# A change to a kernel

A Trainium2 kernel in Tile. Each change is traced through the code before it is run; then its result is given, and at the end why.

## The inputs

From the reference program:

~~~python
D_MODEL = 1024
BATCH = 1
SEQ = 1024
DEPTH = 1
LRU_HEADS = 16
LRU_HEAD_DIM = 64
D_LRU = LRU_HEADS * LRU_HEAD_DIM
SC_GROUPS = 8
SC_GROUP_DIM = 64
D_SC = SC_GROUPS * SC_GROUP_DIM
D_MIX = D_LRU + D_SC
D_IN = 2 * D_LRU + 3 * D_SC
LRU_CONV_WIDTH = 4
SC_CONV_WIDTH = 3
RG_C = 8.0
D_FF = 3 * D_MODEL
FFN_CONV_WIDTH = 3
EPS = 1e-6
MLA_HEADS = 4
QK_NOPE_DIM = 128
QK_ROPE_DIM = 64
QK_DIM = QK_NOPE_DIM + QK_ROPE_DIM
V_HEAD_DIM = 128
Q_LORA_RANK = 512
KV_LORA_RANK = 256
MLA_WIDTH = MLA_HEADS * V_HEAD_DIM
ROPE_THETA = 10000.0
Q_BLOCK = 128
POOL_WINDOWS = (2, 4, 8, 16)
POOL_GROUPS = len(POOL_WINDOWS)
POOL_WIDTH = D_MODEL - MLA_WIDTH
POOL_GROUP_DIM = POOL_WIDTH // POOL_GROUPS
MIX_WIDTH = MLA_WIDTH + POOL_WIDTH
IN_SPLITS = (Q_LORA_RANK, KV_LORA_RANK, QK_ROPE_DIM, MLA_WIDTH, POOL_WIDTH, POOL_WIDTH)
IN_WIDTH = sum(IN_SPLITS)
RMS_EPS = 1e-6
LN_EPS = 1e-5
_drawn_inputs = setup_inputs
def setup_inputs(seed=0):
    out = dict(first_inputs(seed))
    for name, value in second_inputs(seed + 1).items():
        if name != "x":
            out[name + "_2"] = value
    return out
def setup_inputs(seed=0):
    import zlib
    import numpy as np
    out = dict(_drawn_inputs(seed))
    spreads = {}
    factors = {'norm1_g': 3.446,
     'lru_ba': 8.0,
     'lru_bx': 8.0,
     'norm2_g': 5.073,
     'final_g': 2.819,
     'q_norm_g_2': 8.0,
     'kv_norm_g_2': 8.0,
     'pool_scale_2': 3.38,
     'ln_b_2': 2.869}
    for name, (base, spread) in spreads.items():
        noise = np.random.default_rng([zlib.crc32(name.encode()), seed]).standard_normal(out[name].shape)
        drawn = base * np.exp(spread * noise) if base else spread * noise
        out[name] = __import__('jax').numpy.asarray(drawn.astype(out[name].dtype))
    for name, factor in factors.items():
        out[name] = (out[name] * factor).astype(out[name].dtype)
    return out
~~~

## The kernel

This version passes the check below.

~~~python
import math
from contextlib import ExitStack
import numpy as np
import concourse.bass as bass
import concourse.tile as tile
from concourse import mybir
from concourse._compat import with_exitstack
F32 = mybir.dt.float32
F32R = mybir.dt.float32r
BF16 = mybir.dt.bfloat16
I32 = mybir.dt.int32
AF = mybir.ActivationFunctionType
ALU = mybir.AluOpType
ADD, SUB, MUL, MAX = ALU.add, ALU.subtract, ALU.mult, ALU.max
PSUM = bass.MemoryType.PSUM
DRAM = bass.MemoryType.DRAM
P = 128
S = 1024
D = 1024
NT = 8
NU = 35
LEAD = 3
RMS_EPS = 1e-6
LN_EPS = 1e-5
RG_C = 8.0
ALPHA = 2.0 ** 0.25
QK_SCALE = 192.0 ** -0.5
N_CST = 160
def shape_constants():
    c = np.zeros((P, N_CST), np.float32)
    c[:, 0:P] = np.eye(P, dtype=np.float32)
    f = (np.float64(10000.0) ** (-(np.arange(32) / 32))).astype(np.float32)
    c[:, P] = np.tile(f, 4)
    c[:, 130:146] = 1.0 / np.arange(1, 17, dtype=np.float32)
    return c
def turn_parts(e):
    x = (2.0 ** e / (2 * math.pi)) % 1.0
    parts = []
    for s in (12, 24, 36):
        q = round(x * 2.0 ** s) / 2.0 ** s
        parts.append(q)
        x -= q
    return parts
@with_exitstack
def kernel_body(ctx: ExitStack, tc: tile.TileContext, I, out, dumps=None):
    nc = tc.nc
    V, A, G, PE, SY = nc.vector, nc.scalar, nc.gpsimd, nc.tensor, nc.sync
    up = ctx.enter_context(tc.tile_pool(name="up", bufs=1))
    cp = ctx.enter_context(tc.tile_pool(name="cp", bufs=1))
    pp = ctx.enter_context(tc.tile_pool(name="pp", bufs=1, space=PSUM))
    dp = ctx.enter_context(tc.tile_pool(name="dp", bufs=1, space=DRAM))
    count = [0]
    def U(nm, dt=F32, shape=(P, 1024)):
        count[0] += 1
        return up.tile(list(shape), dt, name=f"{nm}_{count[0]}", tag="U", bufs=NU)
    def HT(nm, dt=F32R):
        count[0] += 1
        return up.tile([P, 8, 512], dt, name=f"{nm}_{count[0]}", tag="H", bufs=4)
    def PS(nm):
        count[0] += 1
        return pp.tile([P, 1024], F32, name=f"{nm}_{count[0]}", tag="ps", bufs=4)
    def small(nm, w, bufs=1, dt=F32):
        count[0] += 1
        return cp.tile([P, w], dt, name=f"{nm}_{count[0]}", tag=nm, bufs=bufs)
    def f(ap):
        return ap.bitcast(F32)
    def dump(nm, ap):
        if dumps and nm in dumps:
            nc.gpsimd.dma_start(dumps[nm], ap)
    def split(src, nm, shape=(P, 1024)):
        hi = U(nm + "h", F32R, shape)
        lo = U(nm + "l", F32R, shape)
        A.copy(hi, src)
        V.tensor_tensor(lo, src, f(hi), SUB)
        return hi, lo
    def products(ps, terms):
        n = len(terms)
        for j, (l, r) in enumerate(terms):
            PE.matmul(ps, lhsT=l, rhs=r, start=(j == 0), stop=(j == n - 1))
    def three(l, r, li, ri):
        return [(l[0][li], r[0][ri]), (l[0][li], r[1][ri]), (l[1][li], r[0][ri])]
    cst = cp.tile([P, N_CST], F32, name="cst")
    ident = cst[:, 0:P]
    freq = cst[:, P:P + 1]
    ones = cp.tile([P, P], F32, name="ones")
    eps = cp.tile([P, 4], F32, name="eps")
    vec = cp.tile([P, 96], F32, name="vec")
    fvec = cp.tile([P, 144], F32, name="fvec")
    sp8 = cp.tile([P, 8], F32, name="sp8")
    nsp8 = cp.tile([P, 8], F32, name="nsp8")
    X = []
    for t in range(NT):
        X.append(U(f"x{t}"))
    def g_bcast(ap, nm):
        t = U(nm)
        SY.dma_start(t, ap.partition_broadcast(P))
        return t
    A.dma_start(cst, I["cst"])
    V.memset(ones, 1.0)
    V.memset(eps[:, 0:1], RMS_EPS)
    V.memset(eps[:, 1:2], LN_EPS)
    rows = U("rows", F32, (P, 8, P))
    def vec_load():
        r_lru = I["lru_conv_w"][0].rearrange("j (c p) -> (j c) p", p=P)
        SY.dma_start(rows[0:32, 0, :], r_lru)
        for j, nm in enumerate(("lru_conv_b", "lru_ba", "lru_bx", "lru_lambda")):
            SY.dma_start(rows[32 + 8 * j:40 + 8 * j, 0, :], I[nm][0].rearrange("(c p) -> c p", p=P))
        SY.dma_start(rows[64:76, 0, :], I["sc_conv_w"][0].rearrange("j (c p) -> (j c) p", p=P))
        SY.dma_start(rows[76:80, 0, :], I["q_norm_g_2"].rearrange("(c p) -> c p", p=P))
        SY.dma_start(rows[80:82, 0, :], I["kv_norm_g_2"].rearrange("(c p) -> c p", p=P))
        SY.dma_start(rows[82:86, 0, :], I["pool_scale_2"].rearrange("(c p) -> c p", p=P))
        r_ffn = I["ffn_conv_w"][0].rearrange("j (c p) -> (j c) p", p=P)
        SY.dma_start(rows[0:72, 1, :], r_ffn[0:72, :])
        SY.dma_start(rows[0:72, 2, :], r_ffn[72:144, :])
    def vec_setup():
        ps = PS("vecps")
        PE.transpose(ps[:, 0:86], rows[0:86, 0, :], ident[0:86, 0:86])
        PE.transpose(ps[:, 128:200], rows[0:72, 1, :], ident[0:72, 0:72])
        PE.transpose(ps[:, 256:328], rows[0:72, 2, :], ident[0:72, 0:72])
        A.copy(vec[:, 0:86], ps[:, 0:86])
        A.copy(fvec[:, 0:72], ps[:, 128:200])
        A.copy(fvec[:, 72:144], ps[:, 256:328])
        lam = vec[:, 56:64]
        t = [small(f"spt{j}", 8) for j in range(5)]
        V.tensor_scalar(t[0], lam, -1.0, None, MUL)
        V.tensor_tensor(t[1], lam, t[0], MAX)
        A.activation(t[2], t[1], AF.Exp, scale=-1.0)
        V.tensor_scalar(t[1], t[2], 2.0, None, ADD)
        V.reciprocal(t[3], t[1])
        V.tensor_tensor(t[2], t[2], t[3], MUL)
        V.tensor_tensor(t[3], t[2], t[2], MUL)
        V.tensor_scalar(t[4], t[3], 1.0 / 15.0, None, MUL)
        for d in (13.0, 11.0, 9.0, 7.0, 5.0, 3.0):
            V.scalar_tensor_tensor(t[4], t[4], 1.0 / d, t[3], ADD, MUL)
        V.scalar_tensor_tensor(t[4], t[4], 1.0, t[2], ADD, MUL)
        V.tensor_scalar(t[4], t[4], 2.0, None, MUL)
        V.scalar_tensor_tensor(t[4], t[0], 0.0, t[4], MAX, ADD)
        V.tensor_scalar(sp8, t[4], RG_C, None, MUL)
        V.tensor_scalar(nsp8, t[4], -RG_C, None, MUL)
    def lw(j, c):
        k = j * 8 + c
        return vec[:, k:k + 1]
    def vcol(k):
        return vec[:, k:k + 1]
    def fw(j, fi):
        k = j * 48 + fi
        return fvec[:, k:k + 1]
    due = {}
    step = [0]
    def post(delay, fn):
        due.setdefault(step[0] + delay, []).append(fn)
    class Chunk:
        def __init__(self, load, cut, body):
            self.load, self.cut, self.body = load, cut, body
    def w_cols(ap, c0, nm):
        st = {}
        def load():
            st["raw"] = U(nm, F32, (P, 8, P))
            SY.dma_start(st["raw"], ap[:, c0:c0 + P].rearrange("(k p) c -> p k c", p=P))
        def cut():
            st["w"] = split(st.pop("raw"), nm, (P, 8, P))
        return st, load, cut
    def w_rows(ap, r0s, nm):
        st = {}
        def load():
            st["raw"] = []
            for r0 in r0s:
                t = U(nm)
                SY.dma_start(t, ap[r0:r0 + P, :])
                st["raw"].append(t)
        def cut():
            st["w"] = [split(t, nm) for t in st.pop("raw")]
        return st, load, cut
    H = [[None, None], [None, None]]
    def mm_cols(ps, w, n):
        terms = []
        for k in range(8):
            ix = (slice(None), k, slice(None))
            terms += three(w, (H[0][n], H[1][n]), ix, ix)
        products(ps[:, n * 512:(n + 1) * 512], terms)
    def col_chunk(ap, c0, nm, after, load=None):
        st, ld, cut = w_cols(ap, c0, nm)
        if load is not None:
            ld = lambda: load(st)
        def body(items):
            for it in items:
                it()
            ps = PS(nm)
            mm_cols(ps, st["w"], 0)
            mm_cols(ps, st["w"], 1)
            after(ps)
        ch = Chunk(ld, cut, body)
        ch.st, ch.after, ch.nm = st, after, nm
        return ch
    def mm_rows(ps, y, w, t):
        terms = [[], []]
        for n in range(2):
            li = (slice(None), slice(t * P, (t + 1) * P))
            ri = (slice(None), slice(n * 512, (n + 1) * 512))
            for e in range(len(y)):
                terms[n] += three(y[e], w[e], li, ri)
            products(ps[:, n * 512:(n + 1) * 512], terms[n])
    def add_x(t, ps):
        V.tensor_tensor(X[t], X[t], ps, ADD)
    def row_chunk(ap, r0s, nm, get_y, take):
        st, ld, cut = w_rows(ap, r0s, nm)
        def body(items):
            y = get_y()
            todo = list(items)
            for t in range(NT):
                ps = PS(nm)
                mm_rows(ps, y, st["w"], t)
                take(t, ps)
                if todo:
                    todo.pop(0)()
            for it in todo:
                it()
        ch = Chunk(ld, cut, body)
        ch.st, ch.get_y, ch.nm = st, get_y, nm
        return ch
    def rsqrt_col(v, out, tmp):
        A.activation(tmp[:, 0:1], v, AF.Sqrt)
        V.reciprocal(out, tmp[:, 0:1])
        V.tensor_tensor(tmp[:, 1:2], out, v, MUL)
        V.scalar_tensor_tensor(tmp[:, 1:2], tmp[:, 1:2], -0.5, out, MUL, MUL)
        V.scalar_tensor_tensor(out, tmp[:, 1:2], 1.5, out, ADD, MUL)
    class Norm:
        def __init__(self, gB, inplace):
            self.gB, self.inplace, self.st = gB, inplace, {}
            for a in range(2):
                for n in range(2):
                    H[a][n] = HT(f"H{a}{n}")
        def a(self, t):
            xn = U("xn")
            ss = small("ss", 4, 4)
            self.st[t] = (xn, ss)
            A.activation(xn, X[t], AF.Square, accum_out=ss[:, 0:1])
            A.activation(ss[:, 1:2], ss[:, 0:1], AF.Sqrt, scale=1.0 / D, bias=eps[:, 0:1])
            V.reciprocal(ss[:, 2:3], ss[:, 1:2])
        def b(self, t):
            xn, ss = self.st[t]
            inv, tmp, v = ss[:, 2:3], ss[:, 3:4], ss[:, 0:1]
            G.tensor_scalar(v, v, 1.0 / D, RMS_EPS, MUL, ADD)
            G.tensor_tensor(tmp, inv, v, MUL)
            G.tensor_tensor(tmp, tmp, inv, MUL)
            G.tensor_scalar(tmp, tmp, -0.5, 1.5, MUL, ADD)
            G.tensor_tensor(inv, tmp, inv, MUL)
            dst = X[t] if self.inplace else xn
            V.scalar_tensor_tensor(dst, X[t], inv, self.gB, MUL, MUL)
            self.st[t] = dst
        def T(self, t):
            src = self.st.pop(t)
            ps = PS("T")
            for k in range(8):
                PE.transpose(ps[:, k * P:(k + 1) * P], src[:, k * P:(k + 1) * P], ident)
            v = ps.rearrange("p (k t) -> p k t", k=8)
            sl = (slice(None), slice(None), slice((t % 4) * P, (t % 4 + 1) * P))
            A.copy(H[0][t // 4][sl], v)
            V.tensor_tensor(H[1][t // 4][sl], v, f(H[0][t // 4][sl]), SUB)
    def transition(tile_t, norm, first, second):
        for t in range(NT):
            tile_t(t)
            norm.a(t)
            if t >= 1:
                norm.b(t - 1)
            if t >= 2:
                norm.T(t - 2)
        norm.b(7)
        pa, pb = PS(first.nm), PS(second.nm)
        mm_cols(pa, first.st["w"], 0)
        norm.T(6)
        norm.T(7)
        mm_cols(pb, second.st["w"], 0)
        mm_cols(pa, first.st["w"], 1)
        mm_cols(pb, second.st["w"], 1)
        first.after(pa)
        second.after(pb)
    def joined(row, gname, inplace, first, second):
        g = {}
        def load():
            row.load()
            first.load()
            second.load()
            g["B"] = g_bcast(gname, "gB")
        def cut():
            row.cut()
            first.cut()
            second.cut()
        def body(items):
            todo = list(items)
            for it in todo:
                it()
            y = row.get_y()
            def tile_t(t):
                ps = PS(row.nm)
                mm_rows(ps, y, row.st["w"], t)
                add_x(t, ps)
            transition(tile_t, Norm(g["B"], inplace), first, second)
        return Chunk(load, cut, body)
    w_in = I["w_in"][0]
    w_out = I["w_out"][0]
    Y = {}
    xc_t, ge_t, gwt = {}, {}, {}
    def gate_weights_load():
        for nm in ("lru_wa", "lru_wx"):
            t = U(nm, F32, (P, 8, P))
            gwt[nm, "raw"] = t
            G.memset(t, 0.0)
            w = I[nm][0].rearrange("(c two) i j -> two i c j", two=2)
            SY.dma_start(t[0:64, :, 0:64], w[0])
            SY.dma_start(t[64:128, :, 64:128], w[1])
    def gate_weights_cut():
        for nm in ("lru_wa", "lru_wx"):
            gwt[nm] = split(gwt.pop((nm, "raw")), nm, (P, 8, P))
    def lru_conv(c, ps):
        xc = U("xc")
        A.activation(xc, ps, AF.Identity, bias=vcol(32 + c), scale=lw(3, c))
        for j in range(1, 4):
            V.scalar_tensor_tensor(xc[:, j:], ps[:, :S - j], lw(3 - j, c), xc[:, j:], MUL, ADD)
        xc_t[c] = xc, split(xc, "xc")
    def lru_gates(c):
        xc, xs = xc_t[c]
        pr, pi = PS("pr"), PS("pi")
        cx = (slice(None), c, slice(None))
        for ps, nm in ((pr, "lru_wa"), (pi, "lru_wx")):
            for n in range(2):
                ri = (slice(None), slice(n * 512, (n + 1) * 512))
                products(ps[:, n * 512:(n + 1) * 512], three(gwt[nm], xs, cx, ri))
        xc_t[c] = xc
        post(1, lambda: lru_1(c, pr, pi))
    def lru_1(c, pr, pi):
        r, i = U("r"), U("i")
        A.activation(r, pr, AF.Sigmoid, bias=vcol(40 + c))
        A.activation(i, pi, AF.Sigmoid, bias=vcol(48 + c))
        a, b = U("a"), U("b")
        A.activation(b, r, AF.Tanh, scale=sp8[:, c:c + 1])
        A.activation(a, r, AF.Exp, scale=nsp8[:, c:c + 1])
        A.activation(r, a, AF.Square)
        V.tensor_tensor(i, i, xc_t.pop(c), MUL)
        V.scalar_tensor_tensor(b, r, 1.0, b, ADD, MUL)
        post(1, lambda: lru_2(c, a, b, i))
    def lru_2(c, a, b, i):
        A.activation(b, b, AF.Sqrt)
        V.tensor_tensor(b, b, i, MUL)
        V.tensor_tensor_scan(i, a, b, 0.0, MUL, ADD)
        V.tensor_tensor(i, i, ge_t.pop(c), MUL)
        dump(f"y{c}", i)
        Y[c] = split(i, f"y{c}")
    def x_chunk(c):
        def after(ps):
            post(1, lambda: lru_conv(c, ps))
            post(3, lambda: lru_gates(c))
        return col_chunk(w_in, c * P, f"wx{c}", after)
    def g_chunk(c):
        def gelu(ps):
            ge = U("ge")
            A.activation(ge, ps, AF.Gelu_apprx_tanh)
            ge_t[c] = ge
        return col_chunk(w_in, 1024 + c * P, f"wg{c}", lambda ps: post(1, lambda: gelu(ps)))
    sc_t = {}
    def sc_c_chunk(c):
        def ev(ps):
            t = U("scc")
            A.copy(t, ps)
            sc_t[c] = t
        return col_chunk(w_in, 2560 + c * P, f"wc{c}", lambda ps: post(1, lambda: ev(ps)))
    def sc_x_chunk(c):
        def ev(ps):
            v = sc_t[c]
            V.tensor_tensor(v, v, ps, MUL)
            o = U("sco")
            A.activation(o, v, AF.Copy, scale=vcol(64 + 2 * 4 + c))
            for j in range(1, 3):
                V.scalar_tensor_tensor(o[:, j:], v[:, :S - j], vcol(64 + (2 - j) * 4 + c), o[:, j:], MUL, ADD)
            sc_t[c] = o
        return col_chunk(w_in, 3072 + c * P, f"ws{c}", lambda ps: post(1, lambda: ev(ps)))
    def sc_b_chunk(c):
        def ev(ps):
            o = sc_t.pop(c)
            V.tensor_tensor(o, o, ps, MUL)
            dump(f"y{8 + c}", o)
            Y[8 + c] = split(o, f"y{8 + c}")
        return col_chunk(w_in, 2048 + c * P, f"wb{c}", lambda ps: post(1, lambda: ev(ps)))
    def o_chunk(j):
        return row_chunk(w_out, [2 * j * P, (2 * j + 1) * P], f"wo{j}",
                         lambda: [Y.pop(2 * j), Y.pop(2 * j + 1)], add_x)
    w_up = I["w_up"][0]
    w_down = I["w_down"][0]
    NF = 24
    ff_t, GY = {}, {}
    def ff_chunk(fi, up_half):
        base = NF if up_half else 0
        def conv(ps):
            o = U("ffc")
            A.activation(o, ps, AF.Copy, scale=fw(2, base + fi))
            for j in range(1, 3):
                V.scalar_tensor_tensor(o[:, j:], ps[:, :S - j], fw(2 - j, base + fi), o[:, j:], MUL, ADD)
            if not up_half:
                A.activation(o, o, AF.Gelu_apprx_tanh)
                ff_t[fi] = o
            else:
                g = ff_t.pop(fi)
                V.tensor_tensor(o, o, g, MUL)
                GY[fi] = split(o, f"gy{fi}")
        return col_chunk(w_up, (base + fi) * P, f"wf{base + fi}", lambda ps: post(1, lambda: conv(ps)))
    def d_chunk(j):
        return row_chunk(w_down, [2 * j * P, (2 * j + 1) * P], f"wd{j}",
                         lambda: [GY.pop(2 * j), GY.pop(2 * j + 1)], add_x)
    chunks = []
    x0, g0 = x_chunk(0), g_chunk(0)
    def start_load():
        def x_load(t):
            SY.dma_start(X[t], I["x"][0, t * P:(t + 1) * P, :])
        x_load(0)
        g = g_bcast(I["norm1_g"][0, :], "g1")
        for t in range(1, 4):
            x_load(t)
        x0.load()
        g0.load()
        for t in range(4, NT):
            x_load(t)
        vec_load()
        gate_weights_load()
        start_t["g"] = g
    def start_body(items):
        norm = Norm(start_t["g"], False)
        for t in range(4):
            norm.a(t)
            norm.b(t)
            norm.T(t)
        x0.cut()
        g0.cut()
        pa, pb = PS(x0.nm), PS(g0.nm)
        mm_cols(pa, x0.st["w"], 0)
        for t in range(4, NT):
            norm.a(t)
            norm.b(t)
            norm.T(t)
        mm_cols(pb, g0.st["w"], 0)
        mm_cols(pa, x0.st["w"], 1)
        mm_cols(pb, g0.st["w"], 1)
        x0.after(pa)
        g0.after(pb)
    start_t = {}
    chunks.append(Chunk(start_load, lambda: None, start_body))
    order = "X1 G1 X2 G2 X3 G3 X4 O0 G4 X5 G5 X6 G6 O1 X7 G7 C0 S0 O2 B0 C1 S1 B1 O3 C2 S2 B2 C3 S3 B3 O4"
    kinds = {"X": x_chunk, "G": g_chunk, "C": sc_c_chunk, "S": sc_x_chunk, "B": sc_b_chunk, "O": o_chunk}
    for w in order.split():
        chunks.append(kinds[w[0]](int(w[1:])))
    chunks.append(joined(o_chunk(5), I["norm2_g"][0, :], False, ff_chunk(0, False), ff_chunk(0, True)))
    for fi in range(1, NF):
        chunks.append(ff_chunk(fi, False))
        chunks.append(ff_chunk(fi, True))
        if fi >= 2 and fi % 2 == 0 and fi < NF - 2:
            chunks.append(d_chunk(fi // 2 - 1))
    chunks.append(d_chunk(NF // 2 - 2))
    last_d = d_chunk(NF // 2 - 1)
    w_in2 = I["w_in_2"]
    w_out2 = I["w_out_2"]
    YB, pl_t, pw_t, PL = {}, {}, {}, {}
    R_d = [dp.tile([P, D], F32, name=f"R{t}") for t in range(NT)]
    def pool_weights():
        t = U("pw", F32, (P, 4, P))
        SY.dma_start(t, I["pool_w_2"].rearrange("g c d -> c g d"))
        post(2, lambda: pw_t.update(w=split(t, "pw", (P, 4, P))))
    def u_chunk(g):
        def ev(ps):
            u, s = U("u"), U("us")
            A.copy(u, ps)
            src, w = u, 1
            o = s
            for lvl in range(g + 1):
                A.copy(o[:, 0:w], src[:, 0:w])
                V.tensor_tensor(o[:, w:], src[:, w:], src[:, :S - w], ADD)
                w *= 2
                if lvl < g:
                    src, o = o, (U("us2") if lvl == 0 else src)
                    if o is u:
                        raise AssertionError
            V.tensor_tensor(o[:, 0:w], o[:, 0:w], cst[:, 130:130 + w], MUL)
            V.tensor_scalar(o[:, w:], o[:, w:], 1.0 / w, None, MUL)
            V.tensor_tensor(o, o, u, SUB)
            PL[g] = split(o, "pool")
        return col_chunk(w_in2, 1344 + g * P, f"wu{g}", lambda ps: post(1, lambda: ev(ps)))
    def gb_chunk(g):
        def ev(ps):
            t = U("sgb")
            A.activation(t, ps, AF.Silu)
            pl_t[g] = t
        def mix():
            ps = PS("pm")
            cx = (slice(None), g, slice(None))
            pl = PL.pop(g)
            for n in range(2):
                ri = (slice(None), slice(n * 512, (n + 1) * 512))
                products(ps[:, n * 512:(n + 1) * 512], three(pw_t["w"], pl, cx, ri))
            post(1, lambda: fin(ps))
        def fin(ps):
            t = pl_t.pop(g)
            V.scalar_tensor_tensor(t, ps, vcol(82 + g), t, MUL, MUL)
            dump(f"yb{g}", t)
            YB[g] = split(t, f"yb{g}")
        def after(ps):
            post(1, lambda: ev(ps))
            post(2, mix)
        return col_chunk(w_in2, 1856 + g * P, f"wgb{g}", after)
    def ob_chunk(j):
        def take(t, ps):
            if j == 0:
                V.scalar_tensor_tensor(X[t], X[t], ALPHA, ps, MUL, ADD)
            else:
                add_x(t, ps)
                G.dma_start(R_d[t], X[t])
                if t == NT - 1:
                    X.clear()
        return row_chunk(w_out2, [512 + 2 * j * P, 512 + (2 * j + 1) * P], f"wob{j}",
                         lambda: [YB.pop(2 * j), YB.pop(2 * j + 1)], take)
    rot = {}
    def angles():
        pos = I["positions_2"]
        pi = U("posi", I32, (P, 256))
        for q in range(4):
            SY.dma_start(pi[32 * q:32 * q + 32, :], pos[0, q * 256:(q + 1) * 256].partition_broadcast(32))
        w = U("angw", F32, (P, 4, 256))
        w2 = U("angw2", F32, (P, 4, 256))
        post(1, lambda: angles_2(pi, w, w2))
    def angles_2(pi, w, w2):
        ang, c, n, acc = (w[:, j, :] for j in range(4))
        q1, q2, fin, _ = (w2[:, j, :] for j in range(4))
        MAGIC = 1.5 * 2.0 ** 23
        V.tensor_copy(ang, pi)
        V.tensor_scalar(ang, ang, freq, None, MUL)
        first = True
        for e in (19, 7, -5):
            m = MAGIC * 2.0 ** e
            V.tensor_scalar(c, ang, m, None, ADD)
            V.tensor_scalar(c, c, m, None, SUB)
            V.tensor_tensor(ang, ang, c, SUB)
            V.tensor_scalar(n, c, 2.0 ** -e, None, MUL)
            ka, kb, kc = turn_parts(e)
            V.tensor_scalar(q1, n, ka, None, MUL)
            V.tensor_scalar(q2, q1, MAGIC, None, ADD)
            V.tensor_scalar(q2, q2, MAGIC, None, SUB)
            V.tensor_tensor(q1, q1, q2, SUB)
            V.scalar_tensor_tensor(q1, n, kb, q1, MUL, ADD)
            V.scalar_tensor_tensor(q1, n, kc, q1, MUL, ADD)
            if first:
                V.tensor_copy(acc, q1)
            else:
                V.tensor_tensor(acc, acc, q1, ADD)
            first = False
        V.scalar_tensor_tensor(acc, ang, 1.0 / (2 * math.pi), acc, MUL, ADD)
        V.tensor_scalar(q2, acc, MAGIC, None, ADD)
        V.tensor_scalar(q2, q2, MAGIC, None, SUB)
        V.tensor_tensor(acc, acc, q2, SUB)
        V.tensor_scalar(n, acc, 0.25, None, ADD)
        V.tensor_scalar(q2, n, MAGIC, None, ADD)
        V.tensor_scalar(q2, q2, MAGIC, None, SUB)
        V.tensor_tensor(n, n, q2, SUB)
        TP = 2 * math.pi * (1 - 2.0 ** -22)
        A.activation(q1, acc, AF.Sin, scale=TP)
        A.activation(c, n, AF.Sin, scale=TP)
        V.tensor_scalar(fin, q1, -1.0, None, MUL)
        cd = dp.tile([32, S], F32, name="cos_d")
        sd = dp.tile([32, S], F32, name="sin_d")
        nd = dp.tile([32, S], F32, name="nsin_d")
        for q in range(4):
            sl = slice(32 * q, 32 * q + 32)
            G.dma_start(cd[:, q * 256:(q + 1) * 256], c[sl, :])
            G.dma_start(sd[:, q * 256:(q + 1) * 256], q1[sl, :])
            G.dma_start(nd[:, q * 256:(q + 1) * 256], fin[sl, :])
        def reload():
            C, Sg = U("cosT"), U("sinT")
            for b in range(4):
                SY.dma_start(C[32 * b:32 * b + 32, :], cd)
                SY.dma_start(Sg[32 * b:32 * b + 32, :], nd if b % 2 == 0 else sd)
            rot["C"], rot["S"] = C, Sg
        post(1, reload)
    def rotate(ps, nm):
        a, b = U(nm + "a"), U(nm + "b")
        A.copy(a, ps)
        for r in range(4):
            o = r ^ 1
            G.dma_start(b[32 * r:32 * r + 32, :], a[32 * o:32 * o + 32, :])
        return a, b
    def rotate_2(a, b):
        V.tensor_tensor(a, a, rot["C"], MUL)
        V.tensor_tensor(b, b, rot["S"], MUL)
        V.tensor_tensor(a, a, b, ADD)
        return a
    LQ, LKV, KR, GA = {}, {}, {}, {}
    GA_d = [dp.tile([P, S], F32, name=f"GA{h}") for h in range(4)]
    def low_chunk(store, j, c0, nm, last):
        def ev(ps):
            t = U(nm)
            A.copy(t, ps)
            store[j] = t
            if last is not None:
                last()
        return col_chunk(w_in2, c0, f"{nm}{j}", lambda ps: post(1, lambda: ev(ps)))
    def low_norm(store, n, gk, width, nm):
        acc = U("lsq")
        A.activation(acc, store[0], AF.Square)
        for j in range(1, n):
            sq = U("lsq")
            A.activation(sq, store[j], AF.Square)
            V.tensor_tensor(acc, acc, sq, ADD)
        def sums():
            ps = PS("lss")
            for h in range(2):
                hs = slice(h * 512, (h + 1) * 512)
                PE.matmul(ps[:, hs], lhsT=ones, rhs=acc[:, hs], start=True, stop=True)
            post(1, lambda: fin(ps))
        def fin(ps):
            v, s, y = acc, U("lsd"), U("linv")
            V.tensor_scalar(v, ps, 1.0 / width, RMS_EPS, MUL, ADD)
            A.activation(s, v, AF.Sqrt)
            V.reciprocal(y, s)
            V.tensor_tensor(s, y, v, MUL)
            V.scalar_tensor_tensor(s, s, -0.5, y, MUL, MUL)
            V.scalar_tensor_tensor(y, s, 1.5, y, ADD, MUL)
            for j in range(n):
                t = store[j]
                V.scalar_tensor_tensor(t, t, vcol(gk + j), y, MUL, MUL)
                store[j] = split(t, nm)
        post(1, sums)
    def kr_chunk():
        def load(st):
            raw = U("wkr", F32, (P, 8, P))
            src = w_in2[:, 768:832].rearrange("(k p) c -> p k c", p=P)
            SY.dma_start(raw[:, :, 0:64], src)
            SY.dma_start(raw[:, :, 64:128], src)
            st["raw"] = raw
        def ev(ps):
            a, b = rotate(ps, "kr")
            def fin():
                KR["w"] = split(rotate_2(a, b), "kk")
            post(1, fin)
        return col_chunk(w_in2, 768, "wkr", lambda ps: post(1, lambda: ev(ps)), load=load)
    def ga_chunk(h):
        def ev(ps):
            t = U(f"ga{h}")
            A.activation(t, ps, AF.Silu)
            G.dma_start(GA_d[h], t)
        return col_chunk(w_in2, 832 + h * P, f"wga{h}", lambda ps: post(1, lambda: ev(ps)))
    hooks = {}
    hooks[id(chunks[-8])] = [angles]
    chunks.append(joined(last_d, I["final_g"], True, u_chunk(0), gb_chunk(0)))
    hooks[id(chunks[-1])] = [pool_weights]
    def xq_chunk(j):
        return low_chunk(LQ, j, j * P, "xq", (lambda: low_norm(LQ, 4, 76, 512.0, "lq")) if j == 3 else None)
    def xkv_chunk(j):
        return low_chunk(LKV, j, 512 + j * P, "xkv",
                         (lambda: low_norm(LKV, 2, 80, 256.0, "lkv")) if j == 1 else None)
    QN, QT, KN, WQ, VV = {}, {}, {}, {}, []
    w_uq = I["w_uq_2"].rearrange("(k p) c -> p k c", p=P)
    w_ukv = I["w_ukv_2"]
    def q_rope_chunk(p):
        st = {}
        def load():
            raw = U("wqr", F32, (P, 4, P))
            for j in range(2):
                c0 = (2 * p + j) * 192 + 128
                SY.dma_start(raw[:, :, 64 * j:64 * j + 64], w_uq[:, :, c0:c0 + 64])
            st["raw"] = raw
        def cut():
            st["w"] = split(st.pop("raw"), "wqr", (P, 4, P))
        def body(items):
            for it in items:
                it()
            ps = PS("qr")
            for n in range(2):
                terms = []
                for k in range(4):
                    terms += three(st["w"], LQ[k], (slice(None), k), (slice(None), slice(n * 512, (n + 1) * 512)))
                products(ps[:, n * 512:(n + 1) * 512], terms)
            a, b = rotate(ps, "qr")
            post(1, lambda: q_rope_fin(a, b, p))
        return Chunk(load, cut, body)
    def q_rope_fin(a, b, p):
        hi, lo = split(rotate_2(a, b), "qr")
        G.dma_start(b[0:64, :], f(hi)[64:128, :])
        G.dma_start(f(hi)[64:128, :], f(lo)[0:64, :])
        G.dma_start(f(lo)[0:64, :], b[0:64, :])
        QT[2 * p], QT[2 * p + 1] = hi, lo
    def q_nope_chunk(p):
        st = {}
        def load():
            raw = U("wqn", F32, (P, 2, 4, P))
            for j in range(2):
                h = 2 * p + j
                SY.dma_start(raw[:, j], w_uq[:, :, h * 192:h * 192 + 128])
            st["raw"] = raw
        def cut():
            st["w"] = split(st.pop("raw"), "wqn", (P, 2, 4, P))
        def body(items):
            for it in items:
                it()
            for j in range(2):
                ps = PS("qn")
                for n in range(2):
                    terms = []
                    for k in range(4):
                        terms += three(st["w"], LQ[k], (slice(None), j, k), (slice(None), slice(n * 512, (n + 1) * 512)))
                    products(ps[:, n * 512:(n + 1) * 512], terms)
                QN[2 * p + j] = split(ps, "qn")
            if p == 1:
                LQ.clear()
        return Chunk(load, cut, body)
    def kv_chunk():
        st = {}
        def load():
            st["raw"] = []
            for k in range(2):
                t = U("wkv")
                SY.dma_start(t, w_ukv[k * P:(k + 1) * P, :])
                st["raw"].append(t)
        def cut():
            st["w"] = [split(t, "wkv") for t in st.pop("raw")]
        def body(items):
            for it in items:
                it()
            w = st["w"]
            VV.extend([HT("Vh"), HT("Vl")])
            for t2 in range(4):
                ps = PS("v")
                for j in range(2):
                    t = 2 * t2 + j
                    terms = []
                    for k in range(2):
                        wv = [x.rearrange("p (h two d) -> p h two d", h=4, two=2)[:, :, 1, :] for x in w[k]]
                        li = (slice(None), slice(t * P, (t + 1) * P))
                        terms += three(LKV[k], wv, li, (slice(None),) * 3)
                    products(ps[:, j * 512:(j + 1) * 512], terms)
                v = ps.rearrange("p (t c) -> p t c", t=2)
                sl = (slice(None), slice(2 * t2, 2 * t2 + 2), slice(None))
                A.copy(VV[0][sl], v)
                V.tensor_tensor(VV[1][sl], v, f(VV[0][sl]), SUB)
            for h in range(4):
                ps = PS("kn")
                for n in range(2):
                    terms = []
                    for k in range(2):
                        terms += three(w[k], LKV[k], (slice(None), slice(h * 256, h * 256 + 128)),
                                       (slice(None), slice(n * 512, (n + 1) * 512)))
                    products(ps[:, n * 512:(n + 1) * 512], terms)
                KN[h] = split(ps, "kn")
            LKV.clear()
            attention()
        return Chunk(load, cut, body)
    kinds = {"U": u_chunk, "G": gb_chunk, "O": ob_chunk, "Q": xq_chunk, "K": xkv_chunk, "R": lambda j: kr_chunk(),
             "A": ga_chunk, "r": q_rope_chunk, "n": q_nope_chunk, "V": lambda j: kv_chunk()}
    for w in "U1 G1 U2 G2 U3 O0 G3 K0 K1 R0 Q0 Q1 Q2 Q3 O1 A0 A1 r0 n0 r1 n1 A2 A3 V0".split():
        chunks.append(kinds[w[0]](int(w[1:])))
        if w == "A2":
            hooks[id(chunks[-1])] = [lambda: masks_make()]
    masks = []
    def masks_make():
        pos = I["positions_2"]
        hk, lk = U("hk"), U("lk")
        pk = U("pk", I32)
        SY.dma_start(pk, pos[0, :].partition_broadcast(P))
        qm = U("qm", I32, (P, 16))
        pq, qi = qm[:, 0:8], qm[:, 8:16]
        SY.dma_start(pq, pos[0, :].rearrange("(i p) -> p i", p=P))
        qf = U("qf", F32, (P, 16))
        hq, lq = qf[:, 0:8], qf[:, 8:16]
        ki = U("ki", I32)
        V.tensor_scalar(ki, pk, 12, None, ALU.arith_shift_right)
        V.tensor_scalar(hk, ki, 4096.0, None, MUL)
        V.tensor_scalar(ki, pk, 4095, None, ALU.bitwise_and)
        V.tensor_copy(lk, ki)
        V.tensor_scalar(qi, pq, 12, None, ALU.arith_shift_right)
        V.tensor_scalar(hq, qi, -4096.0, None, MUL)
        V.tensor_scalar(qi, pq, 4095, None, ALU.bitwise_and)
        V.tensor_copy(lq, qi)
        def make(i):
            m = U("mtmp")
            if i % 2 == 0:
                masks.append(U("mask", BF16, (P, 2, S)))
            G.tensor_scalar(m, hk, 1.0, hq[:, i:i + 1], MUL, ADD)
            V.scalar_tensor_tensor(m, lk, lq[:, i:i + 1], m, SUB, ADD)
            V.tensor_scalar(masks[i // 2][:, i % 2, :], m, 0.0, -1e30, ALU.is_gt, MUL)
        for i in range(NT):
            post(i // 3, lambda i=i: make(i))
    def attention():
        N = 32
        sm_t, pt_t, ya, wo, Rt = {}, {}, {}, {}, {}
        def scores(n):
            h, i = divmod(n, 8)
            ps = PS("s")
            qs = (slice(None), slice(i * P, (i + 1) * P))
            half = slice(0, 64)
            for b in range(2):
                ks = (slice(None), slice(b * 512, (b + 1) * 512))
                terms = three(QN[h], KN[h], qs, ks)
                terms.append((QT[h][qs], KR["w"][0][ks]))
                terms.append((QT[h][half, qs[1]], KR["w"][1][half, ks[1]]))
                products(ps[:, b * 512:(b + 1) * 512], terms)
            s = U("sc")
            st = small("st", 4, 4)
            V.tensor_tensor_reduce(s, ps, masks[i // 2][:, i % 2, :], 1.0, -3.0e38, ADD, MAX, st[:, 0:1])
            V.tensor_scalar(st[:, 1:2], st[:, 0:1], -QK_SCALE, None, MUL)
            A.activation(s, s, AF.Exp, scale=QK_SCALE, bias=st[:, 1:2], accum_out=st[:, 2:3])
            sm_t[n] = s, st
        def weights(n):
            s, st = sm_t[n]
            V.reciprocal(st[:, 3:4], st[:, 2:3])
            A.activation(s, s, AF.Copy, scale=st[:, 3:4])
        def turn(n):
            s, _ = sm_t.pop(n)
            if n % 2 == 0:
                pt_t[n // 2] = HT("PT")
            pt = pt_t[n // 2]
            ps = PS("t")
            for k in range(8):
                PE.transpose(ps[:, k * P:(k + 1) * P], s[:, k * P:(k + 1) * P], ident)
            v = ps.rearrange("p (k q) -> p k q", k=8)
            hi = pt[:, :, (n % 2) * P:(n % 2 + 1) * P]
            lo = pt[:, :, 256 + (n % 2) * P:256 + (n % 2 + 1) * P]
            A.copy(hi, v)
            V.tensor_tensor(lo, v, f(hi), SUB)
        def values(j):
            h, q = divmod(j, 4)
            pt = pt_t.pop(j)
            ps = PS("o")
            terms = []
            for k in range(8):
                li = (slice(None), k, slice(h * P, (h + 1) * P))
                vh, vl = VV[0][li], VV[1][li]
                ph, pl = pt[:, k, 0:256], pt[:, k, 256:512]
                terms += [(vh, ph), (vh, pl), (vl, ph)]
            products(ps[:, 0:256], terms)
            g = GA[h][:, q * 256:(q + 1) * 256]
            V.tensor_tensor(g, g, ps[:, 0:256], MUL)
            if q == 3:
                t = GA.pop(h)
                dump(f"ya{h}", t)
                ya[h] = split(t, f"ya{h}")
        def gate_load(h):
            GA[h] = U("ga")
            SY.dma_start(GA[h], GA_d[h])
        gate_load(0)
        for n in range(N + 3):
            if n % 8 == 5 and n // 8 < 3:
                gate_load(n // 8 + 1)
            if n < N:
                scores(n)
                if n % 8 == 1 and n // 8 >= 1:
                    h = n // 8
                    for e in ([0, 1] if h == 1 else [h]):
                        t = U("wo2")
                        SY.dma_start(t, w_out2[e * P:(e + 1) * P, :])
                        wo[e] = t
                if n % 8 == 4 and n // 8 >= 1:
                    h = n // 8
                    for e in ([0, 1] if h == 1 else [h]):
                        wo[e] = split(wo[e], "wo2")
            if n >= 4 and n % 2 == 0:
                values((n - 4) // 2)
            if 2 <= n < N + 2:
                turn(n - 2)
            if n < N:
                weights(n)
            if n >= N - 6 and n - (N - 6) < NT:
                t = n - (N - 6)
                Rt[t] = U("rt")
                SY.dma_start(Rt[t], R_d[t])
        last_product(ya, wo, Rt)
    def last_product(ya, wo, Rt):
        gB, bB = g_bcast(I["ln_g_2"][0, :], "lng"), g_bcast(I["ln_b_2"][0, :], "lnb")
        y = [ya[h] for h in range(4)]
        w = [wo[h] for h in range(4)]
        for t in range(NT):
            if t not in Rt:
                Rt[t] = U("rt")
                SY.dma_start(Rt[t], R_d[t])
            ps = PS("o2")
            mm_rows(ps, y, w, t)
            r = Rt[t]
            last = t >= NT - 2
            bs = small("bs", 12, 2)
            st = small("lst", 8, 2)
            halves = [slice(0, 512), slice(512, 1024)]
            for h, hs in enumerate(halves):
                V.tensor_tensor(r[:, hs], r[:, hs], ps[:, hs], ADD)
                V.bn_stats(bs[:, 6 * h:6 * h + 6], r[:, hs])
            V.bn_aggr(st[:, 0:2], bs)
            v, inv, tmp, nb = st[:, 2:3], st[:, 3:4], st[:, 4:6], st[:, 6:7]
            V.tensor_scalar(v, st[:, 1:2], LN_EPS, None, ADD)
            rsqrt_col(v, inv, tmp)
            V.scalar_tensor_tensor(nb, st[:, 0:1], -1.0, inv, MUL, MUL)
            for hs in (halves if last else [slice(0, 1024)]):
                A.activation(r[:, hs], r[:, hs], AF.Identity, bias=nb, scale=inv)
                E = V if last else G
                E.tensor_tensor(r[:, hs], r[:, hs], gB[:, hs], MUL)
                E.tensor_tensor(r[:, hs], r[:, hs], bB[:, hs], ADD)
                SY.dma_start(out[0, t * P:(t + 1) * P, hs], r[:, hs])
    n = len(chunks)
    for s in range(min(LEAD, n)):
        chunks[s].load()
    base = len(chunks)
    chunks[0].cut()
    for s in range(n):
        step[0] = s
        if s + LEAD < n:
            chunks[s + LEAD].load()
        for fn in hooks.get(id(chunks[s]), ()):
            fn()
        if 0 < s < n - 1:
            chunks[s + 1].cut()
        chunks[s].body(due.pop(s, []))
        if s == 0:
            chunks[1].cut()
        if s == 0:
            vec_setup()
            gate_weights_cut()
    for s in range(n, n + 8):
        step[0] = s
        for it in due.pop(s, []):
            it()
_INS = ['x', 'norm1_g', 'w_in', 'lru_conv_w', 'lru_conv_b', 'lru_wa', 'lru_ba', 'lru_wx', 'lru_bx',
        'lru_lambda', 'sc_conv_w', 'w_out', 'norm2_g', 'w_up', 'ffn_conv_w', 'w_down', 'final_g',
        'positions_2', 'w_in_2', 'q_norm_g_2', 'w_uq_2', 'kv_norm_g_2', 'w_ukv_2', 'pool_w_2',
        'pool_scale_2', 'w_out_2', 'ln_g_2', 'ln_b_2']
_OUT = ((1, 1024, 1024), 'float32')
def kernel(**inputs):
    import concourse.bacc as _bacc
    from concourse.bass_utils import run_bass_kernel_spmd as _run
    nc = _bacc.Bacc("TRN2", target_bir_lowering=False, num_devices=1)
    arrays, aps = {}, {}
    for name in _INS + ["cst"]:
        a = shape_constants() if name == "cst" else np.ascontiguousarray(inputs[name])
        arrays[f"in_{name}_dram"] = a
        aps[name] = nc.dram_tensor(f"in_{name}_dram", a.shape, mybir.dt.from_np(a.dtype), kind="ExternalInput").ap()
    o = nc.dram_tensor("out_0_dram", _OUT[0], mybir.dt.from_np(np.dtype(_OUT[1])), kind="ExternalOutput").ap()
    with tile.TileContext(nc) as tc:
        kernel_body(tc, aps, o)
    r = _run(nc, [arrays], core_ids=[0])
    return r.results[0]["out_0_dram"]
~~~

## The check

Each version is built for the chip and then run in the instruction-level simulator with its race detector on. The run must end, and the outputs must be finite and agree with the reference within bounds. A version can fail by a data race, a semaphore race, a deadlock, NaN or inf, wrong values, a read of memory that it has not written, or a refusal by the build. The simulator fills memory that was never written with NaN and refuses most reads of bytes that still belong to an earlier tile. Tile gives a tile its slot at its first write; tiles of one tag take their slots in the order in which the code first writes them, while other ready work may be reordered; a deadlock over slots is found when the kernel is built.

## Change 1, to the kernel above

~~~diff
--- before.py
+++ after.py
@@ -18,7 +18,7 @@
 S = 1024
 D = 1024
 NT = 8
-NU = 35
+NU = 29
 LEAD = 3
 RMS_EPS = 1e-6
 LN_EPS = 1e-5
~~~

### Trace

1. The diff has one hunk: `NU = 35` becomes `NU = 29`. `NU` is read only in `up.tile(... tag="U", bufs=NU)`. It touches the 4 KiB slots of tag `U`, which hold `X`, weights, splits, masks and score tiles. Tag `H` (4), tag `ps` (4), all shapes, indices and operands keep their text.

2. Space: six slots of 4 KiB fewer makes the pool smaller by 24 KiB per partition, so no shortage of SBUF can arise. Tile orders reuse of a slot behind its last accessor, so fewer slots add waits rather than races. That leaves one question: can the 30th `U` tile be needed while every holder of the 29 slots waits on it or on a later `U` tile?

3. LRU phase, cut of O1 (step 13). Held: X 8, `gwt` 4, Y2 to Y4 6, raw O1 2, two raws, G6's split 2, `xc5` with split 3, `ge5` 1, in all 28. The first split asks for 30. G6's matmuls and `lru_gates(5)` write only PSUM. With X6's tile they take `pr`, `pi` and G6's: four `ps` slots. They free 4 `U` slots, and the cut proceeds. O1 then frees 8 without a new `U` tile. This closes.

4. Second `joined` body. Held: X 8, cos/sin 2, GY 4, `wd` 4, U0 and GB0 4, `gB` 1, U1 split 2, two raws, `pw` 1, in all 28. `Norm.a` needs one `xn`; as `inplace` is True, it is free after the Square. 29 fit exactly.

5. Step n1: `kv_chunk`'s load may lack a slot, but n1's matmuls need just two `ps` tiles and free LQ's 8 plus `wqn`'s 2. This closes too.

6. End of the projections: A2, A3, V0 are the last three steps. `masks_make` is hooked at A2 and runs `post(i // 3, lambda i=i: make(i))`, so i = 6 and 7 fall in V0's items. `chunks[s + 1].cut()` splits `wkv` during A3. The tiles held when `make(6)` starts:
 - `QN` four heads by hi/lo: 8
 - `QT[2 * p], QT[2 * p + 1] = hi, lo`: 4
 - `KR["w"]`: 2
 - `LKV[0..1]` split: 4
 - `wkv` two splits: 4
 - `hk`, `lk`, `qf`: 3, still read by `make(7)`
 - `masks[0..2]`: 3
 The sum is 28.

7. `make(6)` first writes `m` by `G.tensor_scalar(m, hk, ...)`: slot 29. Then `V.tensor_scalar(masks[i // 2][...], m, ...)` first writes `masks[3]`, the 30th tile. `m` cannot go before that, because this same instruction reads it.

8. Can any of the 28 leave early? `QN`, `QT`, `KR`, `masks[0..2]` wait for attention, whose `scores` need `KN`, `U` tiles written later in code. `hk`, `lk`, `qf` wait for `make(7)`, whose `m` comes after `masks[3]`. Only `LKV` and `wkv` remain, read last by the `kn` products for h = 3.

9. Could PE run ahead to h = 3, as in step 3? The `ps` tag has 4 slots. A3's product sits in one: its reader is `ga_chunk`'s `A.activation(t, ps, AF.Silu)`, which first writes a `U` tile. Its post was made at A3, after the posts of `make(6)` and `make(7)` made at A2, so it stands behind both in V0's items. It cannot take a slot ahead of `masks[3]`.

10. Three `ps` slots remain. The four `v` tiles pass through them, since `VV` lies in tag `H`, free once A3's matmuls end. Then `kn` for h = 0, 1, 2 fill the three, each held by `KN[h] = split(ps, "kn")`, which needs `U` tiles. `kn` for h = 3 finds no slot. Each `kn` product reads both k of `LKV` and both `wkv` splits, so all 8 stay held.

11. The cycle: `masks[3]` waits for a `U` slot; `LKV`/`wkv` wait for `kn` 3; that waits for a `ps` slot; those wait for `ga3` or `KN` tiles, which stand behind `masks[3]`. No reordering of ready work breaks it.

12. Attention: at n = 13 it would need PE to run ahead through `scores(15)`, with three `ps` tiles held; that appears feasible but is never reached.

13. Forecast: the build finds a slot deadlock at `masks[3]`, on every schedule that keeps the tag's write order. Steps 3 to 5 are tight but close. No wrong value or stray read precedes it.

Verdict before the run: it deadlocks (chance of passing: 5 in 100).

### Result

The version deadlocked.

~~~text
DeadlockException: Deadlock detected!
Tile mask_1113_9750 (needed by I-9753, InstTensorScalarPtr from kernel.py::783) is waiting for a slot of tag 'U' of pool 'up' (bufs=29); all of that tag's slots are held by hk_1088_9593, kkh_1000_8904, kkl_1001_8905, lk_1089_9594, lkvh_996_8892, lkvh_998_8897, lkvl_997_8893, lkvl_999_8898, mask_1097_9614, mask_1100_9623, mask_1108_9689, mtmp_1112_9749, qf_1092_9599, qnh_1065_9446, qnh_1068_9475, qnh_1083_9560, qnh_1086_9589, qnl_1066_9447, qnl_1069_9476, qnl_1084_9561, qnl_1087_9590, qrh_1062_9414, qrh_1080_9528, qrl_1063_9415, qrl_1081_9529, wkvh_1102_9676, wkvh_1104_9680, wkvl_1103_9677, wkv [cut]
Tile kn_1131_9874 (needed by I-9875, InstMatmult from kernel.py::79) is waiting for a slot of tag 'ps' of pool 'pp' (bufs=4); all of that tag's slots are held by kn_1122_9823, kn_1125_9840, kn_1128_9857, wga3_1111_9700.
If the tiles on a line above must be live at the same time, raise bufs= for their tag or give some of them another tag.
  line 937, in kernel: with tile.TileContext(nc) as tc:
~~~

## Trying a fix

Steps 6 to 11 found this cycle: `mask_1113_9750` is the 30th `U` tile, while `kn_1131_9874` lacks a `ps` slot behind `wga3_1111_9700` and three `kn` tiles. Among the holders, `qf_1092_9599` is 16 columns in a full slot; moving it out supplies the one slot. The equally narrow `qm` is moved likewise.

~~~diff
--- before.py
+++ after.py
@@ -761,8 +761,8 @@
         pk = U("pk", I32)
         SY.dma_start(pk, pos[0, :].partition_broadcast(P))
-        qm = U("qm", I32, (P, 16))
+        qm = small("qm", 16, dt=I32)
         pq, qi = qm[:, 0:8], qm[:, 8:16]
         SY.dma_start(pq, pos[0, :].rearrange("(i p) -> p i", p=P))
-        qf = U("qf", F32, (P, 16))
+        qf = small("qf", 16)
         hq, lq = qf[:, 0:8], qf[:, 8:16]
         ki = U("ki", I32)
~~~

At `masks[3]` the count becomes 27 + `m` + mask = 29. `hk` and `lk` then leave, `ga3` drains, and `kn` 3 gets its `ps` slot, freeing eight. Attention starts with 26 plus `GA`. At n = 13 the 29 slots hold no score tile, yet `scores(13)` to `scores(15)` fit in `ps` and free five. That tight stretch is the main risk. The small tags add 128 bytes per partition, and values stay unchanged. Chance of passing: 85 in 100.

The patched version passed the check.

The run confirms that one slot fewer in use at `masks[3]` is enough and that the attention loop builds with 29 slots; the patched version was not run on a chip. It cures the fault for the check, keeps `NU = 29`, and gives up 128 bytes per partition outside the tag. The `qm` hunk is not proven needed: no `qm` tile is among the printed holders. A quarter-filled slot remains in `posi`.

## Why change 1 failed

The rule that decides the case is stated in the check: tiles of one tag are first written in code order, while other ready work may move. So work ready on PE cannot help once its `ps` slots wait for readers whose own `U` tiles come after `masks[3]`.

Before the change, `NU = 35` protected these lines: the 29 held tiles left six slots, and the 30th took one.

On a chip. The build stops while the instructions are being ordered, so no program exists and nothing reaches a chip.

The trace in hindsight. The forecast was right. Steps 6 and 7 decided it with the count, and steps 9 and 10 with the reason why PE could not free `LKV` and `wkv`.

Step 12, "appears feasible", was a guess without a count. The patched version, which builds and passes with 29 slots, bears out that attention fits; it does not show that the schedule took the path step 12 names. The failing run had already shown that the tight places of steps 3 to 5 did not stop the build first.

To carry over. When `bufs` of a shared tag is cut, count the live tiles at each first write late in the code, and check whether the work that would free a slot needs another tag's slots whose readers first write later tiles of the cut tag. A narrow tile that holds a full slot is a cheap one to move out.
